# A change to a kernel

A Trainium2 kernel in Tile. Each change is traced through the code before it is run; then its result is given, and at the end why.

## The inputs

From the reference program:

~~~python
D_MODEL = 1024
BATCH = 1
SEQ = 256
DEPTH = 2
GRID_W = 64
CTX_LEN = 256
D_FF = 2816
CONV_WIDTH = 31
CONV_PAD = (CONV_WIDTH - 1) // 2
N_Q_HEADS = 16
N_KV_HEADS = 4
HEAD_DIM = 64
WINDOW = 128
BLOCK = 128
ROPE_BASE = 10000.0
NORM_EPS = 1e-6
N_MOD = 9
N_CONV_LAYERS = (DEPTH + 1) // 2
N_ATTN_LAYERS = DEPTH // 2
Q_DIM = N_Q_HEADS * HEAD_DIM
KV_DIM = N_KV_HEADS * HEAD_DIM
kernel_name = "hybrid_conv_swa_macaron_prefix_trunk"
_drawn_inputs = setup_inputs
def setup_inputs(seed: int = 0) -> dict:
    key = jax.random.key(seed)
    ks = jax.random.split(key, 32)
    f32 = jnp.float32
    def nrm(k, shape, s):
        return jax.random.normal(k, shape, f32) * s
    D, F = D_MODEL, D_FF
    NC, NA = N_CONV_LAYERS, N_ATTN_LAYERS
    return {
        "x": nrm(ks[0], (BATCH, SEQ, D), 1.0),
        "c": nrm(ks[1], (BATCH, D), 1.0),
        "ctx": nrm(ks[2], (BATCH, CTX_LEN, D), 1.0),
        "c_ctx": nrm(ks[3], (D,), 1.0),
        "norm_g": 1.0 + nrm(ks[4], (DEPTH, 3, D), 0.05),
        "ada_w": nrm(ks[5], (DEPTH, D, N_MOD * D), D ** -0.5),
        "ada_b": nrm(ks[6], (DEPTH, N_MOD * D), 0.02),
        "ffn1_wi": nrm(ks[7], (DEPTH, D, 2 * F), D ** -0.5),
        "ffn1_wo": nrm(ks[8], (DEPTH, F, D), F ** -0.5),
        "ffn2_wi": nrm(ks[9], (DEPTH, D, 2 * F), D ** -0.5),
        "ffn2_wo": nrm(ks[10], (DEPTH, F, D), F ** -0.5),
        "conv_pw1_w": nrm(ks[11], (NC, D, 2 * D), D ** -0.5),
        "conv_pw1_b": nrm(ks[12], (NC, 2 * D), 0.02),
        "conv_dw_w": nrm(ks[13], (NC, CONV_WIDTH, D), CONV_WIDTH ** -0.5),
        "conv_dw_b": nrm(ks[14], (NC, D), 0.02),
        "conv_ln_g": 1.0 + nrm(ks[15], (NC, D), 0.05),
        "conv_ln_b": nrm(ks[16], (NC, D), 0.02),
        "conv_pw2_w": nrm(ks[17], (NC, D, D), D ** -0.5),
        "conv_pw2_b": nrm(ks[18], (NC, D), 0.02),
        "attn_w_qkv": nrm(ks[19], (NA, D, Q_DIM + 2 * KV_DIM), D ** -0.5),
        "attn_w_o": nrm(ks[20], (NA, Q_DIM, D), Q_DIM ** -0.5),
        "attn_sink": nrm(ks[21], (NA, N_Q_HEADS), 1.0),
        "final_g": 1.0 + nrm(ks[22], (D,), 0.05),
    }
def setup_inputs(seed=0):
    import zlib
    import numpy as np
    out = dict(_drawn_inputs(seed))
    spreads = {}
    factors = {'conv_pw1_b': 8.0,
     'conv_dw_b': 5.915,
     'conv_ln_g': 2.692,
     'conv_ln_b': 7.995,
     'conv_pw2_b': 4.608,
     'attn_sink': 24.715}
    for name, (base, spread) in spreads.items():
        noise = np.random.default_rng([zlib.crc32(name.encode()), seed]).standard_normal(out[name].shape)
        drawn = base * np.exp(spread * noise) if base else spread * noise
        out[name] = __import__('jax').numpy.asarray(drawn.astype(out[name].dtype))
    for name, factor in factors.items():
        out[name] = (out[name] * factor).astype(out[name].dtype)
    return out
~~~

## The kernel

This version passes the check below.

~~~python
from contextlib import ExitStack
import numpy as np
import concourse.bass as bass
import concourse.tile as tile
from concourse import mybir
from concourse.masks import make_identity
from concourse._compat import with_exitstack
F32 = mybir.dt.float32
F32R = mybir.dt.float32r
BF16 = mybir.dt.bfloat16
AF = mybir.ActivationFunctionType
ALU = mybir.AluOpType
P = 128
D = 1024
CT = D // P
T = 256
NFF = 22
GROUPS = ((0, 8), (8, 15), (15, 22))
CW = 31
UW = T + CW - 1
EPS = 1e-6
NEG = -1.0e30
WARM = (24, 6, 4, 2, 6, 3, 6)
HP = 400
MS = {mybir.EngineType.SP, mybir.EngineType.PE}
LAT = slice(0, T)
CTX = slice(T, 2 * T)
SL = (LAT, CTX)
O_ADAB = 0
O_NG = O_ADAB + 144
O_PW1B = O_NG + 48
O_DWW = O_PW1B + 16
O_DWB = O_DWW + CT * CW
O_LNG = O_DWB + 8
O_LNB = O_LNG + 8
O_PW2B = O_LNB + 8
O_FG = O_PW2B + 8
O_CC = O_FG + 8
N_PAR = O_CC + 16
@with_exitstack
def trunk(ctx, tc, a, out):
    nc = tc.nc
    const = ctx.enter_context(tc.tile_pool(name="const", bufs=1))
    rawp = ctx.enter_context(tc.tile_pool(name="rawp", bufs=2))
    hip = ctx.enter_context(tc.tile_pool(name="hip", bufs=4))
    lop = ctx.enter_context(tc.tile_pool(name="lop", bufs=4))
    adap = ctx.enter_context(tc.tile_pool(name="adap", bufs=3))
    mp = ctx.enter_context(tc.tile_pool(name="mp", bufs=1))
    work = ctx.enter_context(tc.tile_pool(name="work", bufs=2))
    small = ctx.enter_context(tc.tile_pool(name="small", bufs=2))
    ps = ctx.enter_context(tc.tile_pool(name="ps", bufs=6, space=bass.MemoryType.PSUM))
    pn = ctx.enter_context(tc.tile_pool(name="pn", bufs=2, space=bass.MemoryType.PSUM))
    par = const.tile([P, N_PAR], F32, name="par")
    X = const.tile([P, CT, 2 * T], F32, name="X")
    HH = const.tile([P, CT, 2 * T], F32R, name="HH")
    HL = const.tile([P, CT, 2 * T], F32R, name="HL")
    HHf = HH.bitcast(F32)
    srow = const.tile([P, 2, D], F32, name="srow")
    junk = const.tile([P, D], BF16, name="junk")
    ident = const.tile([P, P], F32, name="ident")
    ones = const.tile([P, P], F32, name="ones")
    k1024 = const.tile([P, 1], F32, name="k1024")
    nhalf = const.tile([P, 4], F32, name="nhalf")
    scol = const.tile([P, CT, 32], F32, name="scol")
    cols = [const.tile([P, 72, 2], F32, name=f"cols{l}") for l in range(2)]
    sink = const.tile([P, 16], F32, name="sink")
    sink8 = const.tile([P, 16], F32, name="sink8")
    nc.sync.dma_start(out=par, in_=a["par"])
    make_identity(nc, ident)
    nc.vector.memset(ones, 1.0)
    nc.vector.memset(k1024, 1.0 / D)
    nc.vector.memset(nhalf, -0.5)
    nc.vector.memset(scol, 0.0)
    def pcol(off, i):
        return par[:, off + i:off + i + 1]
    stream = []
    got = []
    raws = []
    def fetch(n):
        while len(raws) < min(n, len(stream)):
            ap, sz, eng = stream[len(raws)]
            raw = rawp.tile([P, 2048], F32, tag="raw", name="raw")
            nc.sync.dma_start(out=raw[:, :sz], in_=ap)
            raws.append(raw)
    def load(n):
        while len(got) < min(n, len(stream)):
            i = len(got)
            fetch(i + 1)
            ap, sz, eng = stream[i]
            raw = raws[i]
            raws[i] = None
            hi = hip.tile([P, 2048], F32R, tag="hi", name="hi")
            lo = lop.tile([P, 2048], F32R, tag="lo", name="lo")
            hf = hi.bitcast(F32)
            h = sz // 2
            for q in (slice(0, h), slice(h, sz)):
                nc.scalar.activation(out=hi[:, q], in_=raw[:, q], func=AF.Copy)
                eng.tensor_tensor(out=lo[:, q], in0=raw[:, q], in1=hf[:, q], op=ALU.subtract)
            got.append((hi, lo))
    used = [0]
    def block(ahead=2):
        i = used[0]
        used[0] += 1
        load(i + 1 + ahead)
        b = got[i]
        got[i] = None
        return b
    def add(aps, pool=()):
        for k, (ap, sz) in enumerate(aps):
            stream.append((ap, sz, nc.gpsimd if k in pool else nc.vector))
    def add_ffn(l, w, pool):
        aps = []
        for gi, (lo_, hi_) in enumerate(GROUPS):
            aps += [(a[f"wi{w}_{l}"][j], 2048) for j in range(lo_, hi_)]
            aps += [(a[f"wo{w}_{l}_{gi}"][cp], 2 * (hi_ - lo_) * P) for cp in range(4)]
        add(aps, pool)
    EDGE = (0, 1, 2, 30, 31, 32, 33)
    add_ffn(0, 1, tuple(range(4, 30, 2)) + EDGE[3:] + (1, 2))
    add([(a["pw1"][i], 2048) for i in range(8)], range(8))
    add([(a["dwd"][k][:, :2048 - 128 * (k % 2)], 2048 - 128 * (k % 2)) for k in range(6)], range(6))
    add([(a["pw2"][i], 2048) for i in range(4)], range(4))
    add_ffn(0, 2, EDGE)
    add_ffn(1, 1, EDGE)
    add([(a["qkv"][i], 2048) for i in range(6)], (0, 1))
    add([(a["wo"][i], 2048) for i in range(4)])
    add_ffn(1, 2, EDGE)
    def mm3(o, wh, wl, xh, xl, first, last):
        nc.tensor.matmul(o, wh, xh, start=first, stop=False)
        nc.tensor.matmul(o, wh, xl, start=False, stop=False)
        nc.tensor.matmul(o, wl, xh, start=False, stop=last)
    def split(src, hi, lo, hif):
        nc.scalar.activation(out=hi, in_=src, func=AF.Copy)
        return nc.vector.tensor_tensor(out=lo, in0=src, in1=hif, op=ALU.subtract)
    todo = [(0, t) for t in range(16, 72)] + [(1, t) for t in range(72)]
    LATONLY = set((1, t) for t in range(40, 72))
    done = [0]
    def ada(n):
        for _ in range(n):
            if done[0] >= len(todo):
                return
            l, t = todo[done[0]]
            done[0] += 1
            wt = adap.tile([P, D], F32, tag="adaw", name="adaw")
            nc.sync.dma_start(out=wt, in_=a[f"adaT{l}"][t])
            for s in range(1 if (l, t) in LATONLY else 2):
                nc.vector.tensor_tensor_reduce(
                    out=junk, in0=wt, in1=srow[:, s, :], scale=1.0, scalar=pcol(O_ADAB, 72 * l + t),
                    op0=ALU.mult, op1=ALU.add, accum_out=cols[l][:, t, s:s + 1])
    def ada_until(l, t):
        while done[0] < len(todo) and todo[done[0]] <= (l, t - 1):
            ada(1)
    accj = const.tile([P, 2 * T], F32, name="accj")
    acc = [accj[:, SL[s]] for s in range(2)]
    def accum(s, c, first):
        if first:
            nc.scalar.activation(out=acc[s], in_=X[:, c, SL[s]], func=AF.Square)
        else:
            sq = work.tile([P, T], F32, tag="sq", name="sq")
            nc.scalar.activation(out=sq, in_=X[:, c, SL[s]], func=AF.Square)
            nc.vector.tensor_tensor(out=acc[s], in0=acc[s], in1=sq, op=ALU.add)
    def bcast(cl, dst):
        dg = small.tile([P, 2, P], F32, tag="dg", name="dg")
        nc.vector.tensor_tensor(out=dg, in0=ident[:, None, :].to_broadcast([P, 2, P]),
                                in1=cl[:, :, None].to_broadcast([P, 2, P]), op=ALU.mult)
        nc.tensor.matmul(dst[:, 0:2 * P], ones, dg.rearrange("p b k -> p (b k)"), start=True, stop=True)
    def rstd(s):
        pc = pn.tile([P, 512], F32, tag="pn", name="pn")
        for b in range(2):
            nc.tensor.matmul(pc[:, b:b + 1], acc[s][:, b * P:(b + 1) * P], k1024, start=True, stop=True)
        v = small.tile([P, 2], F32, tag="v", name="v")
        nc.vector.tensor_scalar(out=v, in0=pc[:, 0:2], scalar1=EPS, scalar2=None, op0=ALU.add)
        r = small.tile([P, 2], F32, tag="r", name="r")
        nc.gpsimd.tensor_tensor(out=r, in0=v, in1=nhalf[:, 0:2], op=ALU.pow)
        R = pn.tile([P, 512], F32, tag="pn", name="pn")
        bcast(r, R)
        return R
    coef = {}
    def coefs(l, i):
        if (l, i) not in coef:
            ada_until(l, 24 * i + 16)
            A = small.tile([P, CT, 2], F32, tag="A", name="A")
            ns = 1 if (l, i) == (1, 2) else 2
            for s in range(ns):
                nc.vector.scalar_tensor_tensor(
                    out=A[:, :, s], in0=cols[l][:, 24 * i + 8:24 * i + 16, s], scalar=1.0,
                    in1=par[:, O_NG + 24 * l + 8 * i:O_NG + 24 * l + 8 * i + 8], op0=ALU.add, op1=ALU.mult)
            coef[l, i] = A
        return coef[l, i]
    def norm(s, l, i):
        coefs(l, i)
        with tc.high_priority(offset=HP):
            R = rstd(s)
            for c in range(CT):
                modulate(s, c, l, i, R[:, :T])
    def modulate(s, c, l, i, R):
        t2 = work.tile([P, T], F32, tag="t2", name="t2")
        nc.vector.scalar_tensor_tensor(out=t2, in0=X[:, c, SL[s]], scalar=coef[l, i][:, c, s:s + 1], in1=R,
                                       op0=ALU.mult, op1=ALU.mult)
        sh = cols[l][:, 24 * i + c, s:s + 1]
        nc.scalar.activation(out=HH[:, c, SL[s]], in_=t2, func=AF.Identity, bias=sh, scale=1.0)
        nc.vector.scalar_tensor_tensor(out=HL[:, c, SL[s]], in0=t2, scalar=sh, in1=HHf[:, c, SL[s]],
                                       op0=ALU.add, op1=ALU.subtract)
    def hgate(l, i):
        ada_until(l, 24 * i + 24)
        g = small.tile([P, CT, 2], F32, tag="g", name="g")
        ns = 1 if (l, i) == (1, 2) else 2
        nc.vector.tensor_scalar(out=g[:, :, :ns], in0=cols[l][:, 24 * i + 16:24 * i + 24, :ns], scalar1=0.5,
                                scalar2=None, op0=ALU.mult)
        return g
    def residual(s, c, psrc, gate):
        return nc.vector.scalar_tensor_tensor(out=X[:, c, SL[s]], in0=psrc, scalar=gate, in1=X[:, c, SL[s]],
                                              op0=ALU.mult, op1=ALU.add)
    def ffn(l, i, streams, pre_ctx, mid, per_block, begun=None):
        w = 1 if i == 0 else 2
        both = slice(0, 2 * T) if len(streams) == 2 else LAT
        MH = mp.tile([P, CT, 2 * T], F32R, tag="mh", name="MH")
        ML = mp.tile([P, CT, 2 * T], F32R, tag="ml", name="ML")
        MHf = MH.bitcast(F32)
        order = [None]
        def paced():
            with tc.issue_after(order[0].ins):
                per_block()
        def glu(blk, kk, sl, inter):
            hi, lo = blk
            n = sl.stop - sl.start
            g = ps.tile([P, 512], F32, tag="ps", name="g")
            u = ps.tile([P, 512], F32, tag="ps", name="u")
            def one(dst, q, kt):
                o = (q * 8 + kt) * P
                mm3(dst[:, :n], hi[:, o:o + P], lo[:, o:o + P], HH[:, kt, sl], HL[:, kt, sl], kt == 0, kt == 7)
            if inter:
                for kt in range(CT):
                    one(g, 0, kt)
                    one(u, 1, kt)
            else:
                for kt in range(CT):
                    one(g, 0, kt)
                for kt in range(CT):
                    one(u, 1, kt)
            glu_end(g, u, kk, sl)
        def glu_end(g, u, kk, sl):
            n = sl.stop - sl.start
            sg = work.tile([P, 512], F32, tag="sg", name="sg")
            nc.scalar.activation(out=sg[:, :n], in_=g[:, :n], func=AF.Silu)
            mt = work.tile([P, 512], F32, tag="mt", name="mt")
            nc.vector.tensor_tensor(out=mt[:, :n], in0=sg[:, :n], in1=u[:, :n], op=ALU.mult)
            order[0] = split(mt[:, :n], MH[:, kk, sl], ML[:, kk, sl], MHf[:, kk, sl])
        def outp(blk, n, cp, sl, gate, last):
            hi, lo = blk
            w_ = sl.stop - sl.start
            for cc in range(2):
                c = 2 * cp + cc
                o_ = ps.tile([P, 512], F32, tag="ps", name="o")
                for kk in range(n):
                    o = (cc * n + kk) * P
                    mm3(o_[:, :w_], hi[:, o:o + P], lo[:, o:o + P], MH[:, kk, sl], ML[:, kk, sl], kk == 0, kk == n - 1)
                for s in streams:
                    if SL[s].start >= sl.start and SL[s].stop <= sl.stop:
                        order[0] = residual(s, c, o_[:, SL[s].start - sl.start:SL[s].stop - sl.start], gate[:, c, s:s + 1])
                        if last:
                            accum(s, c, c == 0)
        gate = None
        for gi, (j0, j1) in enumerate(GROUPS):
            j = j0
            if gi == 0 and begun:
                for k, (g, u) in enumerate(begun):
                    glu_end(g, u, k, both)
                j = j0 + len(begun)
                begun = g = u = None
            elif gi == 0:
                hb = [block(), block()]
                if len(streams) == 2:
                    for k in range(2):
                        glu(hb[k], k, LAT, k == 0)
                    pre_ctx()
                    for k in range(2):
                        glu(hb[k], k, CTX, k == 0)
                else:
                    for k in range(2):
                        glu(hb[k], k, LAT, k == 0)
                hb = None
                j = j0 + 2
            while j < j1:
                b = block()
                glu(b, j - j0, both, False)
                if j < j1 - 1:
                    paced()
                j += 1
            if gate is None:
                gate = hgate(l, i)
            last = gi == 2
            two = last and len(streams) == 2
            for cp in range(2 if two else 4):
                b = block()
                outp(b, j1 - j0, cp, both, gate, last)
                if not last:
                    paced()
            if two:
                b = [block(), block()]
                for cp in (2, 3):
                    outp(b[cp - 2], j1 - j0, cp, LAT, gate, True)
                mid()
                for cp in (2, 3):
                    outp(b[cp - 2], j1 - j0, cp, CTX, gate, True)
            b = None
    NFF0 = 3
    R0 = work.tile([P, 2, T], F32, tag="mt", name="R0")
    sel = const.tile([P, 2], F32, name="sel")
    A0 = small.tile([P, CT, 2], F32, tag="A", name="A")
    coef[0, 0] = A0
    b1 = const.tile([P, CT], F32, name="b1")
    gu = [[ps.tile([P, 512], F32, tag="ps", name="gu") for _ in range(2)] for _ in range(NFF0)]
    chunks = []
    def warm(n):
        w_ = pn.tile([P, 512], F32, tag="pn", name="warm")
        for _ in range(n):
            nc.tensor.matmul(w_[:, 0:P], ones, ident, start=True, stop=True)
    def load_chunk():
        j = len(chunks)
        if j in (0, 2, 6):
            big.append(mp.tile([P, 2, CT, 256], F32, tag=("mh", "ml", None, "mh")[j // 2], name="ch"))
        if j == 4:
            ch = [srow[:, q].rearrange("p (k n) -> p k n", n=256) for q in range(2)]
        elif j == 5:
            ch = [adap.tile([P, 4, 256], F32, tag="adaw", name="chh") for _ in range(2)]
        else:
            ch = [big[-1][:, j % 2, 4 * q:4 * q + 4] for q in range(2)]
        if j in (4, 5):
            for q in range(2):
                nc.sync.dma_start(out=ch[q], in_=a["ada0"][j][:, 4 * q:4 * q + 4])
        else:
            nc.sync.dma_start(out=big[-1][:, j % 2], in_=a["ada0"][j])
        chunks.append(ch)
    asbs = {}
    def cols_a(c):
        pa = pn.tile([P, 512], F32, tag="pn", name="pa")
        for k in range(2):
            for q in range(4):
                kt = 2 * q + k
                nc.tensor.matmul(pa[32 * q:32 * q + 32, 0:256], scol[:, kt, :], chunks[c][kt // 4][:, kt % 4], start=k == 0,
                                 stop=k == 1)
        asb = work.tile([P, 512], F32, tag="sg", name="asb")
        i_ = nc.scalar.activation(out=asb[:, 0:256], in_=pa[:, 0:256], func=AF.Copy)
        if c == 5:
            with tc.issue_after(i_.ins):
                load(4)
        asbs[c] = (pa, asb)
    def cols_b(c):
        pa, asb = asbs.pop(c)
        for b in range(2):
            nc.tensor.matmul(pa[:, 256 + 2 * b:258 + 2 * b], asb[:, b * P:(b + 1) * P], sel, start=True, stop=True)
        nc.vector.tensor_scalar(out=A0[:, c, :], in0=pa[:, 258:260], scalar1=b1[:, c:c + 1], scalar2=pcol(O_NG, c),
                                op0=ALU.add, op1=ALU.mult)
        nc.vector.tensor_scalar(out=cols[0][:, c, :], in0=pa[:, 256:258], scalar1=pcol(O_ADAB, c), scalar2=None, op0=ALU.add)
    def modulate2(c):
        t2 = [work.tile([P, T], F32, tag=g, name="t2") for g in ("t2", "sq")]
        sh = [cols[0][:, c, s:s + 1] for s in range(2)]
        for s in range(2):
            nc.vector.scalar_tensor_tensor(out=t2[s], in0=X[:, c, SL[s]], scalar=A0[:, c, s:s + 1], in1=R0[:, s],
                                           op0=ALU.mult, op1=ALU.mult)
        for s in range(2):
            nc.scalar.activation(out=HH[:, c, SL[s]], in_=t2[s], func=AF.Identity, bias=sh[s], scale=1.0)
            nc.vector.scalar_tensor_tensor(out=HL[:, c, SL[s]], in0=t2[s], scalar=sh[s], in1=HHf[:, c, SL[s]],
                                           op0=ALU.add, op1=ALU.subtract)
    def first_mm(c, k):
        hi, lo = hb[k]
        for q in range(2):
            o = (q * 8 + c) * P
            mm3(gu[k][q], hi[:, o:o + P], lo[:, o:o + P], HH[:, c, :], HL[:, c, :], c == 0, c == 7)
    big, hb = [], []
    with tc.manual_schedule(engines=MS):
        nc.scalar.activation(out=scol[:, :, 0:2], in_=par[:, O_CC:O_CC + 16].rearrange("p (t s) -> p t s", s=2),
                             func=AF.Silu)
        nc.vector.tensor_scalar(out=b1, in0=par[:, O_ADAB + 8:O_ADAB + 16], scalar1=1.0, scalar2=None, op0=ALU.add)
        nc.vector.tensor_tensor(out=sel, in0=ident[:, 0:2], in1=ident[:, 32:34], op=ALU.add)
        for q in (2, 3):
            nc.vector.tensor_tensor(out=sel, in0=sel, in1=ident[:, 32 * q:32 * q + 2], op=ALU.add)
        for s in range(2):
            nc.sync.dma_start(out=X[:, :, SL[s]], in_=a["x"][s])
        load_chunk()
        for s in range(2):
            xx = (hip, lop)[s].tile([P, CT, T], F32, tag=("hi", "lo")[s], name="xx")
            nc.scalar.activation(out=xx, in_=X[:, :, SL[s]], func=AF.Square)
            nc.vector.tensor_reduce(out=acc[s], in_=xx.rearrange("p c t -> p t c"), axis=mybir.AxisListType.X, op=ALU.add)
        fetch(1)
        load_chunk()
        fetch(2)
        pc = pn.tile([P, 512], F32, tag="pn", name="pn")
        for b in range(4):
            if b % 2 == 0:
                warm(WARM[b // 2])
            nc.tensor.matmul(pc[:, b:b + 1], accj[:, b * P:(b + 1) * P], k1024, start=True, stop=True)
        r = const.tile([P, 4], F32, name="r0")
        nc.vector.tensor_scalar(out=r, in0=pc[:, 0:4], scalar1=EPS, scalar2=None, op0=ALU.add)
        nc.gpsimd.tensor_tensor(out=r, in0=r, in1=nhalf, op=ALU.pow)
        cols_a(0)
        warm(WARM[2])
        Rp = pn.tile([P, 512], F32, tag="pn", name="pn")
        for s in range(2):
            bcast(r[:, 2 * s:2 * s + 2], Rp[:, SL[s]])
        nc.scalar.activation(out=R0, in_=Rp.rearrange("p (s t) -> p s t", t=T), func=AF.Copy)
        Rp = xx = pc = None
        warm(WARM[3])
        cols_b(0)
        modulate2(0)
        hb.append(block(ahead=0))
        load_chunk()
        fetch(3)
        for _ in range(3):
            load_chunk()
        cols_a(1)
        warm(WARM[4])
        first_mm(0, 0)
        warm(WARM[5])
        cols_b(1)
        modulate2(1)
        hb.append(block(ahead=0))
        cols_a(2)
        warm(WARM[6])
        first_mm(1, 0)
        cols_b(2)
        modulate2(2)
        first_mm(0, 1)
        hb.append(block(ahead=0))
        first_mm(1, 1)
        load_chunk()
        load_chunk()
        fetch(4)
        cols_a(3)
        first_mm(2, 0)
        cols_b(3)
        modulate2(3)
        first_mm(2, 1)
        for c in range(3):
            first_mm(c, 2)
        for c in range(3, 8):
            if c + 1 < 8:
                cols_a(c + 1)
            first_mm(c, 0)
            if c + 1 < 8:
                cols_b(c + 1)
                modulate2(c + 1)
            for k in (1, 2):
                first_mm(c, k)
        nc.sync.dma_start(out=srow[:, 0, :], in_=a["c"].broadcast_to([P, D]))
        nc.sync.dma_start(out=srow[:, 1, :], in_=a["cctx"].broadcast_to([P, D]))
        nc.sync.dma_start(out=sink, in_=a["sink"].broadcast_to([P, 16]))
        nc.scalar.activation(out=srow, in_=srow, func=AF.Silu)
        nc.vector.tensor_scalar(out=sink8, in0=sink, scalar1=8.0, scalar2=None, op0=ALU.mult)
    chunks = big = hb = None
    ffn(0, 0, (0, 1), pre_ctx=None, mid=lambda: norm(0, 0, 1), per_block=lambda: ada(2 + (done[0] % 5 == 0)), begun=gu)
    Dt = mp.tile([P, CT, 2 * T], F32, tag="mh", name="Dt")
    U = mp.tile([P, CT, 2, UW], F32, tag="ml", name="U")
    nc.gpsimd.memset(U[:, :, :, 0:15], 0.0)
    nc.gpsimd.memset(U[:, :, :, 15 + T:UW], 0.0)
    SK = adap.tile([P, 2, 2 * T], F32, tag="adaw", name="SK")
    S1, K0 = SK[:, 0], SK[:, 1]
    def pw1(blk, c, sl, inter):
        hi, lo = blk
        n = sl.stop - sl.start
        u = ps.tile([P, 512], F32, tag="ps", name="u")
        g = ps.tile([P, 512], F32, tag="ps", name="g")
        def one(dst, q, kt):
            o = (q * 8 + kt) * P
            mm3(dst[:, :n], hi[:, o:o + P], lo[:, o:o + P], HH[:, kt, sl], HL[:, kt, sl], kt == 0, kt == 7)
        if inter:
            for kt in range(CT):
                one(u, 0, kt)
                one(g, 1, kt)
        else:
            for kt in range(CT):
                one(u, 0, kt)
            for kt in range(CT):
                one(g, 1, kt)
        with tc.high_priority(offset=HP):
            sg = work.tile([P, 512], F32, tag="sg", name="sg")
            nc.scalar.activation(out=sg[:, :n], in_=g[:, :n], func=AF.Sigmoid, bias=pcol(O_PW1B, 8 + c), scale=1.0)
            for s in range(2):
                if SL[s].start >= sl.start and SL[s].stop <= sl.stop:
                    q = slice(SL[s].start - sl.start, SL[s].stop - sl.start)
                    nc.vector.scalar_tensor_tensor(out=U[:, c, s, 15:15 + T], in0=u[:, q], scalar=pcol(O_PW1B, c), in1=sg[:, q],
                                                   op0=ALU.add, op1=ALU.mult)
    def wk(c, k):
        return pcol(O_DWW, c * CW + k)
    def dview(c, a_, b_):
        return Dt[:, c, a_ * T:b_ * T].rearrange("p (s t) -> p s t", t=T)
    def stats(c, a_, b_):
        q = slice(a_ * T, b_ * T)
        d = Dt[:, c, q]
        if c == 0:
            nc.vector.tensor_copy(out=S1, in_=d)
            nc.scalar.activation(out=accj, in_=d, func=AF.Square)
        else:
            nc.vector.tensor_tensor(out=S1[:, q], in0=S1[:, q], in1=d, op=ALU.add)
            sq = work.tile([P, 512], F32, tag="sg", name="sqj")
            nc.scalar.activation(out=sq[:, q], in_=d, func=AF.Square)
            nc.vector.tensor_tensor(out=accj[:, q], in0=accj[:, q], in1=sq[:, q], op=ALU.add)
    def taps_v(c, a_, b_):
        A_ = dview(c, a_, b_)
        Bt = work.tile([P, 512], F32, tag="mt", name="B")
        B_ = Bt[:, a_ * T:b_ * T].rearrange("p (s t) -> p s t", t=T)
        def src(k):
            return U[:, c, a_:b_, k:k + T]
        nc.scalar.activation(out=A_, in_=src(0), func=AF.Identity, scale=wk(c, 0), bias=pcol(O_DWB, c))
        if c in (0, 2):
            nc.scalar.activation(out=B_, in_=src(1), func=AF.Copy, scale=wk(c, 1))
        else:
            nc.vector.scalar_tensor_tensor(out=B_, in0=src(1), scalar=wk(c, 1),
                                           in1=K0[:, a_ * T:b_ * T].rearrange("p (s t) -> p s t", t=T),
                                           op0=ALU.mult, op1=ALU.subtract)
            yield
        for k in range(2, CW):
            d = A_ if k % 2 == 0 else B_
            nc.vector.scalar_tensor_tensor(out=d, in0=src(k), scalar=wk(c, k), in1=d, op0=ALU.mult, op1=ALU.add)
            yield
        nc.vector.tensor_tensor(out=A_, in0=A_, in1=B_, op=ALU.add)
        if c == 0:
            return
        if c == 2:
            nc.vector.tensor_tensor(out=Dt[:, c, :], in0=Dt[:, c, :], in1=K0, op=ALU.subtract)
        yield
        stats(c, a_, b_)
    def taps_02():
        yield from taps_v(0, 0, 2)
        pk = pn.tile([P, 512], F32, tag="pn", name="pn")
        nc.tensor.matmul(pk, ones, Dt[:, 0, :], start=True, stop=True)
        g2_ = taps_v(2, 0, 2)
        for _ in range(5):
            next(g2_)
            yield
        nc.scalar.activation(out=K0, in_=pk, func=AF.Copy, scale=1.0 / P)
        for _ in range(2):
            next(g2_)
            yield
        nc.vector.tensor_tensor(out=Dt[:, 0, :], in0=Dt[:, 0, :], in1=K0, op=ALU.subtract)
        stats(0, 0, 2)
        yield from g2_
    def taps_p(c, a_, b_):
        n = b_ - a_
        A_ = dview(c, a_, b_)
        nc.scalar.activation(out=A_, in_=U[:, c, a_:b_, 0:T], func=AF.Identity, scale=wk(c, 0), bias=pcol(O_DWB, c))
        for k0 in range(1, CW, 2):
            pr = adap.tile([P, 2, 2, T], F32, tag="adaw", name="pr")
            for k in (k0, k0 + 1):
                nc.scalar.activation(out=pr[:, k - k0, :n], in_=U[:, c, a_:b_, k:k + T], func=AF.Copy, scale=wk(c, k))
            for q in range(2):
                nc.gpsimd.tensor_tensor(out=A_, in0=A_, in1=pr[:, q, :n], op=ALU.add)
            yield
        q = slice(a_ * T, b_ * T)
        nc.gpsimd.tensor_tensor(out=Dt[:, c, q], in0=Dt[:, c, q], in1=K0[:, q], op=ALU.subtract)
        stats(c, a_, b_)
    class Queue:
        def __init__(self):
            self.gens = []
        def pump(self, n):
            while n > 0 and self.gens:
                try:
                    next(self.gens[0])
                    n -= 1
                except StopIteration:
                    self.gens.pop(0)
    qv, qp = Queue(), Queue()
    UHL = []
    def split_u(c):
        if not UHL:
            UHL.append(hip.tile([P, 3, 2, UW], F32R, tag="hi", name="UH"))
            UHL.append(lop.tile([P, 3, 2, UW], F32R, tag="lo", name="UL"))
        uh, ul = (z[:, c - 5] for z in UHL)
        with tc.high_priority(offset=HP):
            split(U[:, c], uh, ul, UHL[0].bitcast(F32)[:, c - 5])
    def taps_t(c, a_, b_, halves):
        n = (b_ - a_) * T
        o_ = ps.tile([P, 512], F32, tag="ps", name="o")
        ov = o_[:, :n].rearrange("p (s t) -> p s t", t=T)
        uh, ul = (z[:, c - 5, a_:b_] for z in UHL)
        for hb in range(2):
            hi, lo = halves(hb)
            for kk in range(16 - hb):
                k = 16 * hb + kk
                mm3(ov, hi[:, kk * P:(kk + 1) * P], lo[:, kk * P:(kk + 1) * P], uh[:, :, k:k + T], ul[:, :, k:k + T],
                    k == 0, k == CW - 1)
        q = slice(a_ * T, b_ * T)
        nc.vector.scalar_tensor_tensor(out=Dt[:, c, q], in0=o_[:, :n], scalar=pcol(O_DWB, c), in1=K0[:, q],
                                       op0=ALU.add, op1=ALU.subtract)
        stats(c, a_, b_)
    def ln(s):
        with tc.high_priority(offset=HP):
            pc = pn.tile([P, 512], F32, tag="pn", name="pn")
            for b in range(2):
                nc.tensor.matmul(pc[:, b:b + 1], S1[:, s * T + b * P:s * T + (b + 1) * P], k1024, start=True, stop=True)
                nc.tensor.matmul(pc[:, 2 + b:3 + b], acc[s][:, b * P:(b + 1) * P], k1024, start=True, stop=True)
            st = small.tile([P, 4], F32, tag="st", name="st")
            nc.vector.tensor_copy(out=st, in_=pc[:, 0:4])
            v = small.tile([P, 2], F32, tag="v", name="v")
            nc.vector.tensor_tensor(out=v, in0=st[:, 0:2], in1=st[:, 0:2], op=ALU.mult)
            nc.vector.scalar_tensor_tensor(out=v, in0=st[:, 2:4], scalar=EPS, in1=v, op0=ALU.add, op1=ALU.subtract)
            r = small.tile([P, 2], F32, tag="r", name="r")
            nc.gpsimd.tensor_tensor(out=r, in0=v, in1=nhalf[:, 0:2], op=ALU.pow)
            mr = small.tile([P, 2], F32, tag="mr", name="mr")
            nc.vector.tensor_tensor(out=mr, in0=st[:, 0:2], in1=r, op=ALU.mult)
            R = pn.tile([P, 512], F32, tag="pn", name="pn")
            bcast(r, R)
            bcast(mr, R[:, T:])
            for c in range(CT):
                t2 = work.tile([P, T], F32, tag="t2", name="t2")
                nc.vector.tensor_tensor(out=t2, in0=Dt[:, c, SL[s]], in1=R[:, :T], op=ALU.mult)
                nc.vector.tensor_tensor(out=t2, in0=t2, in1=R[:, T:], op=ALU.subtract)
                y = work.tile([P, T], F32, tag="sq", name="sq")
                nc.scalar.activation(out=y, in_=t2, func=AF.Silu, scale=pcol(O_LNG, c), bias=pcol(O_LNB, c))
                split(y, HH[:, c, SL[s]], HL[:, c, SL[s]], HHf[:, c, SL[s]])
    def proj(blk, cp, s, gate, bias, rh=None, rl=None):
        hi, lo = blk
        for cc in range(2):
            c = 2 * cp + cc
            o_ = ps.tile([P, 512], F32, tag="ps", name="o")
            for kt in range(CT):
                o = (cc * 8 + kt) * P
                xh, xl = (HH[:, kt, SL[s]], HL[:, kt, SL[s]]) if rh is None else (rh[:, kt], rl[:, kt])
                mm3(o_[:, :T], hi[:, o:o + P], lo[:, o:o + P], xh, xl, kt == 0, kt == 7)
            if bias is None:
                residual(s, c, o_[:, :T], gate[:, c, s:s + 1])
            else:
                y = work.tile([P, 512], F32, tag="mt", name="y")[:, :T]
                nc.scalar.activation(out=y, in_=o_[:, :T], func=AF.Identity, bias=pcol(bias, c), scale=1.0)
                residual(s, c, y, gate[:, c, s:s + 1])
            accum(s, c, c == 0)
    hb = [block(), block()]
    for c in range(2):
        pw1(hb[c], c, LAT, c == 0)
    norm(1, 0, 1)
    for c in range(2):
        pw1(hb[c], c, CTX, c == 0)
    hb = None
    qv.gens += [taps_02(), taps_v(3, 0, 2), taps_v(4, 0, 2)]
    qp.gens += [taps_p(1, 0, 2)]
    for c in range(2, CT):
        b = block(ahead=2 if c < 6 else 1)
        qp.pump(2)
        qv.pump(13)
        pw1(b, c, slice(0, 2 * T), False)
        if c >= 5:
            split_u(c)
    b = None
    def halves(hb):
        blk = block(ahead=2)
        qv.pump(13)
        qp.pump(1)
        return blk
    taps_t(5, 0, 1, halves)
    taps_t(6, 0, 2, halves)
    tb = [block(ahead=2 - k) for k in range(2)]
    taps_t(7, 0, 1, lambda hb: tb[hb])
    qv.pump(1000)
    qp.pump(1000)
    for _ in taps_v(5, 1, 2):
        pass
    ln(0)
    taps_t(7, 1, 2, lambda hb: tb[hb])
    tb = None
    UHL.clear()
    ln(1)
    ada_until(0, 72)
    g2 = cols[0][:, 40:48, :]
    pb = [block(ahead=3 - k) for k in range(4)]
    for cp in range(4):
        proj(pb[cp], cp, 0, g2, O_PW2B)
    norm(0, 0, 2)
    for cp in range(4):
        proj(pb[cp], cp, 1, g2, O_PW2B)
    pb = None
    ffn(0, 2, (0, 1), pre_ctx=lambda: norm(1, 0, 2), mid=lambda: norm(0, 1, 0), per_block=lambda: ada(1))
    ffn(1, 0, (0, 1), pre_ctx=lambda: norm(1, 1, 0), mid=lambda: norm(0, 1, 1), per_block=lambda: ada(2))
    cst = rawp.tile([P, 2048], F32, tag="raw", name="cst")
    nc.sync.dma_start(out=cst[:, :1536], in_=a["cst"])
    msk = cst[:, 0:1024].rearrange("p (b k) -> p b k", b=2)
    cosT, sinT = cst[:, 1024:1280], cst[:, 1280:1536]
    QH = mp.tile([P, 4096], F32R, tag="mh", name="QH")
    QL = mp.tile([P, 4096], F32R, tag="ml", name="QL")
    QHf = QH.bitcast(F32)
    norm(1, 1, 1)
    def rope(src, o):
        t = work.tile([P, T], F32, tag="sq", name="sq")
        nc.vector.stream_shuffle(out=t, in_=src, mask=[j ^ 16 for j in range(32)])
        t2 = work.tile([P, T], F32, tag="t2", name="t2")
        nc.vector.tensor_tensor(out=t2, in0=src, in1=cosT, op=ALU.mult)
        nc.vector.tensor_tensor(out=t, in0=t, in1=sinT, op=ALU.mult)
        nc.vector.tensor_tensor(out=t2, in0=t2, in1=t, op=ALU.add)
        split(t2, QH[:, o:o + T], QL[:, o:o + T], QHf[:, o:o + T])
    def qblock(b_):
        hi, lo = block(ahead=2 if b_ < 2 else 1)
        for q in range(2):
            o_ = ps.tile([P, 512], F32, tag="ps", name="o")
            for kt in range(CT):
                o = (q * 8 + kt) * P
                mm3(o_[:, :T], hi[:, o:o + P], lo[:, o:o + P], HH[:, kt, LAT], HL[:, kt, LAT], kt == 0, kt == 7)
            rope(o_[:, :T], (2 * b_ + q) * T)
    qblock(0)
    qblock(1)
    hi, lo = block()
    for q in range(2):
        o_ = ps.tile([P, 512], F32, tag="ps", name="o")
        for kt in range(CT):
            o = (q * 8 + kt) * P
            mm3(o_, hi[:, o:o + P], lo[:, o:o + P], HH[:, kt, :], HL[:, kt, :], kt == 0, kt == 7)
        k0 = 2048 + q * 512
        rope(o_[:, :T], k0)
        split(o_[:, T:], QH[:, k0 + T:k0 + 512], QL[:, k0 + T:k0 + 512], QHf[:, k0 + T:k0 + 512])
    hi, lo = block(ahead=1)
    for tb in range(4):
        o_ = ps.tile([P, 512], F32, tag="ps", name="o")
        for kt in range(CT):
            tk = slice(tb * P, (tb + 1) * P)
            o = kt * T
            mm3(o_[:, :T], HH[:, kt, tk], HL[:, kt, tk], hi[:, o:o + T], lo[:, o:o + T], kt == 0, kt == 7)
        v0 = 3072 + tb * T
        split(o_[:, :T], QH[:, v0:v0 + T], QL[:, v0:v0 + T], QHf[:, v0:v0 + T])
    hi = lo = None
    OH = hip.tile([P, CT, T], F32R, tag="hi", name="OH")
    OL = lop.tile([P, CT, T], F32R, tag="lo", name="OL")
    OHf = OH.bitcast(F32)
    Ss, dens, PT = {}, {}, {}
    def scores(u):
        t, h = u // 2, u % 2
        i = t // 4
        S = adap.tile([P, 2, 512], F32, tag="adaw", name="S")
        Ss[u] = S
        rows = slice(64 * h, 64 * h + 64)
        kh, kl = (z[rows, 2048 + i * 512:2560 + i * 512] for z in (QH, QL))
        mx = small.tile([P, 2], F32, tag="mx", name="mx")
        for qb in range(2):
            sc = ps.tile([P, 512], F32, tag="ps", name="sc")
            q0 = t * T + qb * P
            mm3(sc, QH[rows, q0:q0 + P], QL[rows, q0:q0 + P], kh, kl, True, True)
            nc.vector.tensor_tensor_reduce(
                out=S[:, qb, :], in0=sc, in1=msk[:, qb, :], scale=1.0, scalar=sink8[:, u:u + 1],
                op0=ALU.add, op1=ALU.max, accum_out=mx[:, qb:qb + 1])
        nb = small.tile([P, 2], F32, tag="nb", name="nb")
        nc.vector.tensor_scalar(out=nb, in0=mx, scalar1=-0.125, scalar2=None, op0=ALU.mult)
        den = small.tile([P, 2], F32, tag="den", name="den")
        for qb in range(2):
            nc.scalar.activation(out=S[:, qb, :], in_=S[:, qb, :], func=AF.Exp, scale=0.125,
                                 bias=nb[:, qb:qb + 1], accum_out=den[:, qb:qb + 1])
        es = small.tile([P, 2], F32, tag="es", name="es")
        nc.scalar.activation(out=es, in_=nb, func=AF.Exp, bias=sink[:, u:u + 1], scale=1.0)
        nc.vector.tensor_tensor(out=den, in0=den, in1=es, op=ALU.add)
        nc.vector.reciprocal(out=den, in_=den)
        for qb in range(2):
            nc.gpsimd.tensor_scalar(out=S[:, qb, :], in0=S[:, qb, :], scalar1=den[:, qb:qb + 1], scalar2=0.0,
                                    op0=ALU.mult, op1=ALU.add)
    def weights_t(u):
        t, h = u // 2, u % 2
        if h == 0:
            PT[t] = (hip.tile([P, 4, 512], F32R, tag="hi", name="PTH"), lop.tile([P, 4, 512], F32R, tag="lo", name="PTL"))
        PTHf = PT[t][0].bitcast(F32)
        S = Ss.pop(u)
        for qb in range(2):
            pt = ps.tile([P, 512], F32, tag="ps", name="pt")
            for kb in range(4):
                nc.tensor.transpose(out=pt[:, kb * P:(kb + 1) * P], in_=S[:, qb, kb * P:(kb + 1) * P], identity=ident)
            q0 = h * T + qb * P
            ptv = pt.rearrange("p (k q) -> p k q", k=4)
            split(ptv, PT[t][0][:, :, q0:q0 + P], PT[t][1][:, :, q0:q0 + P], PTHf[:, :, q0:q0 + P])
    def values(t):
        i = t // 4
        PH, PL = PT.pop(t)
        o_ = ps.tile([P, 512], F32, tag="ps", name="o")
        for kb in range(4):
            v0 = 3072 + kb * T + i * P
            mm3(o_, QH[:, v0:v0 + P], QL[:, v0:v0 + P], PH[:, kb, :], PL[:, kb, :], kb == 0, kb == 3)
        for h in range(2):
            rows = slice(64 * h, 64 * h + 64)
            split(o_[rows, h * T:(h + 1) * T], OH[rows, t], OL[rows, t], OHf[rows, t])
    scores(0)
    scores(1)
    for u in range(16):
        if u + 2 < 16:
            scores(u + 2)
        if u == 0:
            qblock(2)
        if u == 2:
            qblock(3)
        weights_t(u)
        if u % 2 == 0 and u:
            values(u // 2 - 1)
    values(7)
    g2 = cols[1][:, 40:48, :]
    ada_until(1, 48)
    for cp in range(4):
        b = block()
        proj(b, cp, 0, g2, None, OH, OL)
    norm(0, 1, 2)
    ffn(1, 2, (0,), pre_ctx=None, mid=None, per_block=lambda: ada(1))
    R = rstd(0)
    for q in range(2):
        O = adap.tile([P, 4, T], F32, tag="adaw", name="O")
        for c in range(4):
            nc.vector.scalar_tensor_tensor(out=O[:, c], in0=X[:, 4 * q + c, LAT], scalar=pcol(O_FG, 4 * q + c), in1=R[:, :T],
                                           op0=ALU.mult, op1=ALU.mult)
        nc.sync.dma_start(out=out[:, 4 * q:4 * q + 4], in_=O)
def _cols(v):
    return np.asarray(v).reshape(-1, P).T
def _lhs(w, tiles):
    k = w.shape[0] // P
    w = w.reshape(k, P, -1, P)[:, :, tiles]
    return w.transpose(1, 2, 0, 3).reshape(P, -1)
def _rope_consts():
    pos = np.arange(T)
    inv = (np.float32(10000.0) ** (-np.arange(16, dtype=np.float32) / np.float32(16))).astype(np.float32)
    row = (pos // 64).astype(np.float32)
    col = (pos % 64).astype(np.float32)
    ang = np.stack([row[:, None] * inv, col[:, None] * inv], axis=1)
    cos, sin = np.cos(ang), np.sin(ang)
    C = np.zeros((64, T), np.float32)
    S = np.zeros((64, T), np.float32)
    for ax in range(2):
        for hf in range(2):
            d = ax * 32 + hf * 16
            C[d:d + 16] = cos[:, ax].T
            S[d:d + 16] = sin[:, ax].T if hf else -sin[:, ax].T
    return np.concatenate([C, C]), np.concatenate([S, S])
def _consts():
    i = np.arange(P)[:, None, None] + P * np.arange(2)[None, :, None]
    j = np.arange(512)[None, None, :]
    m = np.where((j < T) & (np.abs(i - j) > 128), np.float32(NEG), np.float32(0)).astype(np.float32)
    C, S = _rope_consts()
    return np.concatenate([m.reshape(P, 1024), C, S], axis=1).astype(np.float32)
def _arrays(i):
    i = {k: np.asarray(v) for k, v in i.items()}
    a = {}
    xx = np.concatenate([i["x"][0], i["ctx"][0]], axis=0).T
    a["x"] = xx.reshape(CT, P, 2, T).transpose(2, 1, 0, 3)
    a["c"] = i["c"].reshape(1, D)
    a["cctx"] = i["c_ctx"].reshape(1, D)
    cc = np.stack([i["c"][0], i["c_ctx"]], axis=1).reshape(CT, P, 2).transpose(1, 0, 2).reshape(P, 16)
    a["par"] = np.concatenate([
        _cols(i["ada_b"].reshape(-1)), _cols(i["norm_g"].reshape(-1)), _cols(i["conv_pw1_b"][0]),
        i["conv_dw_w"][0].reshape(CW, CT, P).transpose(2, 1, 0).reshape(P, CT * CW), _cols(i["conv_dw_b"][0]),
        _cols(i["conv_ln_g"][0]), _cols(i["conv_ln_b"][0]), _cols(i["conv_pw2_b"][0]), _cols(i["final_g"]), cc], axis=1)
    a["ada0"] = i["ada_w"][0][:, :2048].reshape(CT, P, 2, CT, P).transpose(3, 1, 0, 2, 4).reshape(CT, P, CT, 256)
    for l in range(2):
        a[f"adaT{l}"] = i["ada_w"][l].T.reshape(72, P, D)
        for w in (1, 2):
            wi = i[f"ffn{w}_wi"][l].reshape(CT, P, 2, NFF, P)
            a[f"wi{w}_{l}"] = wi.transpose(3, 1, 2, 0, 4).reshape(NFF, P, 2048)
            wo = i[f"ffn{w}_wo"][l]
            for g, (j0, j1) in enumerate(GROUPS):
                a[f"wo{w}_{l}_{g}"] = np.stack([_lhs(wo[j0 * P:j1 * P], [2 * q, 2 * q + 1]) for q in range(4)])
    a["pw1"] = np.stack([_lhs(i["conv_pw1_w"][0], [c, 8 + c]) for c in range(8)])
    dwd = np.zeros((3, 2, P, 16, P), np.float32)
    for c in range(3):
        for k in range(CW):
            dwd[c, k // 16, np.arange(P), k % 16, np.arange(P)] = i["conv_dw_w"][0, k, (5 + c) * P:(6 + c) * P]
    a["dwd"] = dwd.reshape(6, P, 2048)
    a["pw2"] = np.stack([_lhs(i["conv_pw2_w"][0], [2 * q, 2 * q + 1]) for q in range(4)])
    heads = [4 * (2 * (t // 4) + h) + t % 4 for t in range(8) for h in range(2)]
    wq = i["attn_w_qkv"][0]
    q = wq[:, :1024].reshape(D, 16, 64)[:, heads].reshape(D, 1024)
    blocks = [_lhs(q, [2 * b, 2 * b + 1]) for b in range(4)]
    blocks[2:2] = [_lhs(wq[:, 1024:1280], [0, 1]), wq[:, 1280:].reshape(CT, P, T).transpose(1, 0, 2).reshape(P, 2048)]
    a["qkv"] = np.stack(blocks)
    wo = i["attn_w_o"][0].reshape(16, 64, D)[heads].reshape(D, D)
    a["wo"] = np.stack([_lhs(wo, [2 * q, 2 * q + 1]) for q in range(4)])
    a["sink"] = i["attn_sink"][0][heads].reshape(1, 16)
    a["cst"] = _consts()
    return {k: np.ascontiguousarray(v) for k, v in a.items()}
def _build(nc, arrays):
    aps = {k: nc.dram_tensor(f"in_{k}", v.shape, mybir.dt.from_np(v.dtype), kind="ExternalInput").ap()
           for k, v in arrays.items()}
    out = nc.dram_tensor("out_0", (P, CT, T), F32, kind="ExternalOutput").ap()
    with tile.TileContext(nc, schedule_with_timeline_sim=True) as tc:
        trunk(tc, aps, out)
def kernel(**inputs):
    import concourse.bacc as _bacc
    from concourse.bass_utils import run_bass_kernel_spmd as _run
    arrays = _arrays(inputs)
    nc = _bacc.Bacc("TRN2", target_bir_lowering=False, num_devices=1)
    _build(nc, arrays)
    r = _run(nc, [{f"in_{k}": v for k, v in arrays.items()}], core_ids=[0])
    o = np.asarray(r.results[0]["out_0"])
    return np.ascontiguousarray(o.transpose(2, 1, 0).reshape(1, T, D))
~~~

## The check

Each version is built for the chip and then run in the instruction-level simulator with its race detector on. The run must end, and the outputs must be finite and agree with the reference within bounds. A version can fail by a data race, a semaphore race, a deadlock, NaN or inf, wrong values, a read of memory that it has not written, or a refusal by the build. The simulator fills memory that was never written with NaN and refuses most reads of bytes that still belong to an earlier tile. Tile gives a tile its slot at its first write; tiles of one tag take their slots in the order in which the code first writes them, while other ready work may be reordered; a deadlock over slots is found when the kernel is built.

## Change 1, to the kernel above

~~~diff
--- before.py
+++ after.py
@@ -129,8 +129,8 @@
         nc.tensor.matmul(o, wh, xl, start=False, stop=False)
         nc.tensor.matmul(o, wl, xh, start=False, stop=last)
     def split(src, hi, lo, hif):
-        nc.scalar.activation(out=hi, in_=src, func=AF.Copy)
-        return nc.vector.tensor_tensor(out=lo, in0=src, in1=hif, op=ALU.subtract)
+        i_ = nc.scalar.activation(out=hi, in_=src, func=AF.Copy)
+        return i_, nc.vector.tensor_tensor(out=lo, in0=src, in1=hif, op=ALU.subtract)
     todo = [(0, t) for t in range(16, 72)] + [(1, t) for t in range(72)]
     LATONLY = set((1, t) for t in range(40, 72))
     done = [0]
@@ -244,7 +244,7 @@
             nc.scalar.activation(out=sg[:, :n], in_=g[:, :n], func=AF.Silu)
             mt = work.tile([P, 512], F32, tag="mt", name="mt")
             nc.vector.tensor_tensor(out=mt[:, :n], in0=sg[:, :n], in1=u[:, :n], op=ALU.mult)
-            order[0] = split(mt[:, :n], MH[:, kk, sl], ML[:, kk, sl], MHf[:, kk, sl])
+            order[0] = split(mt[:, :n], MH[:, kk, sl], ML[:, kk, sl], MHf[:, kk, sl])[1]
         def outp(blk, n, cp, sl, gate, last):
             hi, lo = blk
             w_ = sl.stop - sl.start
@@ -484,11 +484,18 @@
         return pcol(O_DWW, c * CW + k)
     def dview(c, a_, b_):
         return Dt[:, c, a_ * T:b_ * T].rearrange("p (s t) -> p s t", t=T)
+    pend, late = [], []
     def stats(c, a_, b_):
+        if c == 0:
+            nc.vector.tensor_copy(out=S1, in_=Dt[:, 0, :])
+        pend.append((c, a_, b_))
+        while late and pend:
+            with tc.issue_after(late[0]):
+                stats_now(*pend.pop(0))
+    def stats_now(c, a_, b_):
         q = slice(a_ * T, b_ * T)
         d = Dt[:, c, q]
         if c == 0:
-            nc.vector.tensor_copy(out=S1, in_=d)
             nc.scalar.activation(out=accj, in_=d, func=AF.Square)
         else:
             nc.vector.tensor_tensor(out=S1[:, q], in0=S1[:, q], in1=d, op=ALU.add)
@@ -567,7 +574,7 @@
             UHL.append(lop.tile([P, 3, 2, UW], F32R, tag="lo", name="UL"))
         uh, ul = (z[:, c - 5] for z in UHL)
         with tc.high_priority(offset=HP):
-            split(U[:, c], uh, ul, UHL[0].bitcast(F32)[:, c - 5])
+            return split(U[:, c], uh, ul, UHL[0].bitcast(F32)[:, c - 5])[0]
     def taps_t(c, a_, b_, halves):
         n = (b_ - a_) * T
         o_ = ps.tile([P, 512], F32, tag="ps", name="o")
@@ -639,7 +646,8 @@
         qv.pump(13)
         pw1(b, c, slice(0, 2 * T), False)
         if c >= 5:
-            split_u(c)
+            su = split_u(c)
+    late.append(su.ins)
     b = None
     def halves(hb):
         blk = block(ahead=2)
~~~

### Trace

1. The hunks, in the diff's order:
   - `split` now returns a pair: the ACT copy instruction and the DVE subtract.
   - `glu_end` takes `[1]` of the pair for `order[0]`.
   - `stats` keeps the `S1` copy for c == 0, queues `(c, a_, b_)` in `pend`, and drains `pend` under `tc.issue_after(late[0])`. The old body becomes `stats_now`, touching `accj`, `S1`, `Dt` and a work tile of tag "sg" (bufs=2).
   - `split_u` returns element `[0]`, the ACT instruction.
   - The pw1 loop stores it in `su`, and `late.append(su.ins)` follows the loop.

   No shape, pool, bank or tile size changes.

2. Does any caller of `split` break on the pair? The callers are `glu_end`, `split_u`, `ln`, `rope`, the K half and V code of the attention block, `weights_t` and `values`. Only `glu_end` and `split_u` use the result. `paced` reads `order[0].ins`. With `[1]`, `order[0]` is the same DVE subtract as before, and the other writer of `order[0]` is `residual`, which is untouched. Closed.

3. Is `su` bound and of the right kind? The loop `for c in range(2, CT)` reaches c = 5, 6, 7, each setting `su`, so after the loop it is the ACT copy for `U[:, 7]`. The `return` inside `with tc.high_priority(offset=HP)` exits that context normally. `cols_a` already does `i_ = nc.scalar.activation(...)` and `tc.issue_after(i_.ins)`, so `.ins` on an ACT result is the form that call takes. `late` and `pend` are defined before any generator runs. Closed.

4. When is each `stats` called? Counting yields on `qv`:
   - `taps_v(0, 0, 2)` yields 29 times (k = 2..30), since c = 0 takes the ACT branch and returns before the last yield.
   - `taps_02` then yields 5 and 2, making 36. The 37th `next` subtracts K0 from `Dt[:, 0]` and calls `stats(0, 0, 2)`. With `pump(13)` per trip this is in the third trip (c = 4).
   - `taps_v(2)` yields 29 + 1 = 30, of which 7 are used, so `taps_02` ends at 59. The 60th request calls `stats(2)`, in the fifth trip (c = 6).
   - `taps_v(3)` yields 1 + 29 + 1 = 31, ending at 90. Six trips give 78, so `stats(3)` falls in the first `halves` pump (79 to 91).

   So at `late.append` the list is `pend = [(0,0,2), (2,0,2)]`.

5. Drain order: at the first `halves` call `stats(3)` appends and the `while` drains 0, 2, 3 by `pop(0)`. Is `accj` initialised before it is added to? Entry 0 is first and does `nc.scalar.activation(out=accj, in_=d, func=AF.Square)` over all 512 columns. Entry 2 then adds. The order of the additions matches the old one, so even rounding is unchanged.

6. Could `taps_p(1)` get in front? It has 15 yields, and `pump(2)` over six trips makes 12. The `halves` pumps make 13, 14 (channel 5), 15, and the fourth (channel 6) runs to `stats(1)`. By then `late` is set and c = 0 has drained. `stats(5, 0, 1)` comes after the second `halves`, which is also after the first drain. Closed.

7. `S1`: `nc.vector.tensor_copy(out=S1, in_=Dt[:, 0, :])` is still traced at the c == 0 call, before any `S1` add. `dview(0, 0, 2)` and the old `q` cover columns 0 to 512, the same extent. Nothing but `stats_now` adds to `S1`. Closed.

8. Do the deferred reads still see the same bytes? Entry 0 reads `Dt[:, 0, 0:512]` later than before. Its writers are the taps, the A_+B_ add and the K0 subtract, all traced before the call. `Dt[:, 2]` has its K0 subtract before its `stats`. Channels 3 to 7 write their own slices. No later write touches slices 0 or 2 before the drain. Closed.

9. Does anything read or overwrite `accj` in the gap between the c == 0 call and the drain? `norm(1, 0, 1)` reads `acc[1]` before the loop at c = 2. The next `accum` is in `proj`, far later. `pw1` and the taps do not name it. The Square's write after that norm's read is an ordinary tracked dependency. Closed.

10. Is anything left in `pend` when `ln(0)` reads `S1` and `acc[0]`? From the first `halves` on, each `stats` call empties `pend`. `qv.pump(1000)`, `qp.pump(1000)` and the `taps_v(5, 1, 2)` loop finish channels 4 and the second half of 5, each draining in place. The remaining call, `taps_t(7, 1, 2)`, touches only columns 256 to 511, drains at once, and precedes `ln(1)`. Each channel's two halves are counted once. Closed.

11. Can the new edges close a cycle? `issue_after` adds a NoSync edge only on the given instruction's engine, here ACT, so it holds the Squares behind the copy of `U[:, 7]`. DVE adds get no direct edge. Every user of `late[0]` is traced after `su`. What `su` needs is U channel 7, the UH slot, and the ACT queue; none depends on a deferred write of `accj` or `S1`, or on a deferred Square.

12. Slots of tag "sg": do the deferred `sqj` tiles block `pw1`'s `sg`? Tiles of one tag are first written in code order. Previously the channel 2 `sqj` stood between `pw1` tiles. Now all `sg` tiles of the eight channels come first, and `sqj` follows the loop. If a `sqj`'s first write had stood in the code before that of `pw1(7)`'s `sg`, yet been held behind `su`, then `pw1(7)`'s `sg` would have waited on it and `su` on `pw1(7)`: a cycle. The `while late and pend` guard prevents it, since `late` is empty until the loop ends, and `stats_now` writes its tile only when run. Two slots release as each add reads `sqj`. Closed.

13. The UH and UL slots: does keeping `su` and `late` alive hold the "hi" slot past `UHL.clear()`? Four `pb` blocks need four "hi" slots afterwards. `Dt` and `U` stay bound to the end of `trunk` while `ffn(0, 2, ...)` writes new tiles in tags "mh" and "ml" with bufs=1, so a Python name alone does not keep a slot; the release follows the accessors. `su.ins` adds no access to UH. What the builder does beyond that is not printed. The "adaw" slot of `SK` ends at the same reads as before, K0 in `taps_t(7, 1, 2)` and S1 in `ln(1)`.

14. Engine legality: the moved instructions are the same ACT Squares and DVE adds on SBUF fp32 operands. Same-engine and ACT-to-DVE dependencies through `accj`, `S1` and `sqj` go through tiles, so their semaphores are generated. A NoSync edge is a pure ordering addition and removes none. No PSUM tile is held longer: `pk` and `o_` have no reader in the deferred part.

15. Weighing: no fault was met. The riskiest new thing is the Square held behind `su`, with its "sg" slot. It closes on `while late and pend` together with `late.append(su.ins)` standing after the last `pw1`. The riskiest moved access is the initialising write of `accj`, closed by `pend.pop(0)` with c = 0 first. The residual doubt is the retained instruction handle. The version is expected to pass with the same values as before.

Verdict before the run: it passes the check (chance of passing: 92 in 100).

### Result

The version passed the check.

## Why change 1 passed

A near version read memory that it had not written, or went out of bounds:

~~~text
RuntimeError: Attempt to read data for sbuf tensor SK_2954 (id: 303) accessed memory that's potentially conflicting with
  - pr_3328 (line 549, id: 336)
~~~

From that version to this one:

~~~diff
--- before.py
+++ after.py
@@ -487,4 +487,6 @@
     pend, late = [], []
     def stats(c, a_, b_):
+        if c == 0:
+            nc.vector.tensor_copy(out=S1, in_=Dt[:, 0, :])
         pend.append((c, a_, b_))
         while late and pend:
@@ -495,5 +497,4 @@
         d = Dt[:, c, q]
         if c == 0:
-            nc.vector.tensor_copy(out=S1, in_=d)
             nc.scalar.activation(out=accj, in_=d, func=AF.Square)
         else:
@@ -646,5 +647,6 @@
         pw1(b, c, slice(0, 2 * T), False)
         if c >= 5:
-            split_u(c)
+            su = split_u(c)
+    late.append(su.ins)
     b = None
     def halves(hb):
~~~

The change moves every write of statistics except the copy into `S1` behind a list, `late`, so it could most easily break where `pend` is not drained before `ln(0)`. `late.append(su.ins)`, after the last `pw1`, opens `while late and pend`; the first `halves` pump then drains channels 0, 2 and 3 in that order, and each later call drains at once.

The near version's printed difference has no append, so `late` stays empty and `stats_now` never runs. The copy into `S1` sat inside it, so `S1` was never written. `SK` still got its slot, because `K0` is written by the ACT copy of `pk`. By then `taps_p` had put `pr` tiles through the same three "adaw" slots, so the `S1` half still held `pr` bytes. The first read of `S1` in trace order is the matmul in `ln(0)`, likely the reader; the message names `SK_2954` and `pr_3328` only.

In this version the copy stands in `stats` itself, outside the guard, and the append supplies the sums. The copy alone would give an initialised `S1` without the other channels, hence wrong statistics (not run). The rule, that most reads of bytes still owned by an earlier tile are refused, comes from the check's text and the message.

On a chip. No chip run of this version is shown, and a pass in the simulator leaves that open.

The trace in hindsight. The forecast was right. Steps 4, 5, 7 and 10 decide it: the drain starts at the first `halves` pump, channel 0 is first, `S1` is initialised, and nothing is left before `ln(0)`.

Step 10 is false in "`qv.pump(1000)` ... finish channels 4": `taps_v(4, 0, 2)` yields 31 times, from 91 to 121, so request 122 calls `stats(4)`. That lies in the fourth `halves` pump (118 to 130), before `qv.pump(1000)`. The conclusion is unaffected.

Step 13 partly rests on unprinted builder behaviour about retained handles; the pass settles that doubt for this build. The trace did not note that `SK` reuses a slot that held `pr` tiles.

To carry over. When accumulation is deferred into a list behind a guard, check that something opens the guard and that the list is empty before the first reader. Check also that each part of a shared tile gets its own first write, since writing `K0` does not initialise `S1`.
